# A change to a kernel

A Trainium2 kernel in Tile. Each change is traced through the code before it is run; then its result is given, and at the end why.

## The inputs

From the reference program:

~~~python
D_MODEL = 1024
BATCH = 1
SEQ = 512
DEPTH = 2
PLE_DIM = 256
Q_BLOCK = 128
RNN_WIDTH = 512
RNN_BLOCKS = 8
CONV_WIDTH = 4
LRU_C = 8.0
DSA_HEADS = 8
DSA_HEAD_DIM = 64
IDX_HEADS = 4
IDX_DIM = 64
DSA_TOPK_MAX = 256
MLA_HEADS = 16
MLA_Q_LORA = 512
MLA_KV_LORA = 256
MLA_NOPE = 64
MLA_ROPE = 32
MLA_V = 64
ROPE_BASE = 10000.0
D_FF = 4 * D_MODEL
DN_ALPHA = (2 * DEPTH) ** 0.25
DN_BETA = (8 * DEPTH) ** -0.25
LN_EPS = 1e-5
RMS_EPS = 1e-6
N_EVEN = (DEPTH + 1) // 2
N_ODD = DEPTH // 2
EVEN_SPLITS = (RNN_WIDTH, RNN_WIDTH, DSA_HEADS * DSA_HEAD_DIM, DSA_HEAD_DIM, DSA_HEAD_DIM,
               IDX_HEADS * IDX_DIM, IDX_DIM, IDX_HEADS)
EVEN_IN = sum(EVEN_SPLITS)
EVEN_MIX = RNN_WIDTH + DSA_HEADS * DSA_HEAD_DIM
MLA_DOWN = MLA_Q_LORA + MLA_KV_LORA + MLA_ROPE
MLA_MIX = MLA_HEADS * MLA_V
CTX_LEN = 256
GRID_W = 64
BLOCK = 128
WINDOW = 128
EPS = 1e-6
N_MOD = 6
D_FF_2 = 4 * D_MODEL
A_HEADS = 4
A_HEAD_DIM = D_MODEL // 8
A_WIDTH = A_HEADS * A_HEAD_DIM
B_HEADS = 8
def setup_inputs(seed=0):
    out = dict(first_inputs(seed))
    for name, value in second_inputs(seed + 1).items():
        if name != "x":
            out[name + "_2"] = value
    return out
def setup_inputs(seed=0):
    import zlib
    import numpy as np
    out = dict(_drawn_inputs(seed))
    spreads = {}
    factors = {'hy_conv_b': 6.707,
     'hy_ga_b': 8.0,
     'hy_gx_b': 8.0,
     'mla_q_norm': 8.0,
     'mla_kv_norm': 8.0,
     'norm1_g_2': 3.348,
     'mlstm_norm_g_2': 8.0,
     'swa_q_norm_g_2': 8.0,
     'swa_k_norm_g_2': 8.0,
     'swa_sink_2': 8.0,
     'c_q_norm_g_2': 8.0,
     'c_k_norm_g_2': 8.0}
    for name, (base, spread) in spreads.items():
        noise = np.random.default_rng([zlib.crc32(name.encode()), seed]).standard_normal(out[name].shape)
        drawn = base * np.exp(spread * noise) if base else spread * noise
        out[name] = __import__('jax').numpy.asarray(drawn.astype(out[name].dtype))
    for name, factor in factors.items():
        out[name] = (out[name] * factor).astype(out[name].dtype)
    return out
~~~

## The kernel

This version passes the check below. Parts that the changes do not touch are left out, as marked.

~~~python
# ... lines 1 to 5 stand in the diff
from concourse._compat import with_exitstack
F32 = mybir.dt.float32
F32R = mybir.dt.float32r
BF = mybir.dt.bfloat16
AF = mybir.ActivationFunctionType
ALU = mybir.AluOpType
PSUM = bass.MemoryType.PSUM
P = 128
D = 1024
S = 512
NT = 4
DFF = 4096
# ... lines 18 to 21 left out
class Net:
    def __init__(self, ctx, tc, a):
        self.tc, self.nc, self.a = tc, tc.nc, a
        pool = lambda **k: ctx.enter_context(tc.tile_pool(**k))
        self.cp = pool(name="const", bufs=1)
        self.rawp = pool(name="raw", bufs=2)
        self.wtp = pool(name="wt", bufs=11)
# ... lines 29 to 41 stand in the diff
        return self.rawp.tile(shape, F32, tag="raw", name=self.nm("raw"))
    def wt(self, shape):
        return self.wtp.tile(shape, F32R, tag="wt", name=self.nm("wt"))
    def xrow(self):
        return self.xp.tile([P, D], F32, tag="x", name=self.nm("x"))
    def act(self, shape, dt=F32R):
        return self.actp.tile(list(shape), dt, tag="act", name=self.nm("act"))
    def sm(self, shape, dt=F32, tag="s", bufs=8):
        return self.smp.tile(list(shape), dt, tag=tag, name=self.nm("sm"), bufs=bufs)
    def ps(self, tag, shape=(P, 512)):
        pool, bufs = self.pst[tag]
        return pool.tile(list(shape), F32, tag=tag, name=self.nm(tag), bufs=bufs)
# ... lines 54 to 63 stand in the diff
            if next(self.bg[0], None) is None:
                self.bg.pop(0)
    def drain(self):
# ... lines 67 to 74 stand in the diff
    def split(self, hi, lo, src, scale=None):
        nc = self.nc
        if scale is None:
            nc.scalar.copy(hi, src)
            nc.vector.tensor_tensor(lo, src, hi.bitcast(F32), op=ALU.subtract)
        else:
            nc.scalar.activation(hi, src, AF.Copy, scale=scale)
            nc.vector.scalar_tensor_tensor(lo, src, scale, hi.bitcast(F32), op0=ALU.mult, op1=ALU.subtract)
    def weight(self, pieces, cuts=()):
# ... lines 84 to 97 left out
        held = []
        for k0, k1, c0, c1 in parts:
            hi, lo = self.wt([P, k1 - k0, c1 - c0]), self.wt([P, k1 - k0, c1 - c0])
# ... lines 101 to 107 left out
        at.shape = (k, n)
        return at
    def mm3(self, ps, terms):
        seq = [(a, b) for a, _, b, _ in terms] + [(a, b) for a, _, _, b in terms] + [(a, b) for _, a, b, _ in terms]
        for i, (l, r) in enumerate(seq):
            self.nc.tensor.matmul(ps, lhsT=l, rhs=r, start=(i == 0), stop=(i == len(seq) - 1))
    def kview(self, w):
        return w.rearrange("(k p) n -> p k n", p=P)
    def bcast(self, t, vec):
        self.nc.sync.dma_start(t, bass.AP(tensor=vec.tensor, offset=vec.offset, ap=[[0, P], [1, vec.shape[0]]]))
        return t
    def new_xT(self, T=S, nk=8):
        return [[self.act([P, 4, T]) for _ in range(nk // 4)] for _ in range(2)]
    def xk(self, xT, k):
        return xT[0][k // 4][:, k % 4, :], xT[1][k // 4][:, k % 4, :]
    def to_T(self, row, xT, t, nk=8, c0=0):
        nc = self.nc
        for g in range(nk // 4):
            ps = self.ps("tp", [P, 4, P])
            for j in range(4):
                f = c0 + (g * 4 + j) * P
                nc.tensor.transpose(ps[:, j, :], row[:, f:f + P], self.ident)
            self.split(xT[0][g][:, :, t * P:(t + 1) * P], xT[1][g][:, :, t * P:(t + 1) * P], ps)
# ... lines 131 to 134 left out
    def layer_norm(self, row, g, b):
        nc = self.nc
        st = self.sm([P, 2, 6], tag="st", bufs=4)
# ... lines 138 to 141 left out
        rs = self.sm([P, 1])
# ... lines 143 to 145 left out
    def lin_fm(self, pieces, xT, T, evac, tiles=None):
        nk, n = pieces[0].shape[1], sum(p.shape[2] for p in pieces)
        tiles = tiles or [(c, P) for c in range(0, n, P)]
        w = self.weight(pieces, [c for c, _ in tiles[1:] if c % (1024 // nk) == 0])
        for i, (c, m) in enumerate(tiles):
            ps = self.ps("mm", [P, T])
            self.mm3(ps[:m], [(*w(k, c, c + m), *self.xk(xT, k)) for k in range(nk)])
            evac(i, ps)
    def lin_tmp(self, groups, xT, nt, evac):
        ws = [self.weight(p) for p in groups]
        n = ws[0].shape[1]
        for t in range(nt):
            ps = self.ps("mm", [P, n])
            sl = slice(t * P, (t + 1) * P)
            terms = []
            for k in range(4 * len(ws)):
                xh, xl = self.xk(xT, k)
                terms.append((xh[:, sl], xl[:, sl], *ws[k // 4](k % 4, 0, n)))
            self.mm3(ps, terms)
            evac(t, ps)
    def lin_tm(self, w, xT, nt, evac, nk=8, cols=((0, 512), (512, 1024))):
# ... lines 167 to 215 stand in the diff
        nc.sync.dma_start(self.ident, a["c_ident"])
        self.mhalf = self.const([P, 1], name="mhalf")
        nc.vector.memset(self.mhalf, -0.5)
        self.tri = self.const([P, P], name="tri")
        nc.gpsimd.dma_start(self.tri, a["c_tri"])
        self.identb, self.trib = self.const([P, P], BF, name="identb"), self.const([P, P], BF, name="trib")
        nc.vector.tensor_copy(self.identb, self.ident)
        nc.vector.tensor_copy(self.trib, self.tri)
    def first_block(self):
        nc, a = self.nc, self.a
        rows = []
        self.bg.append(self.ada_all())
        for t in range(NT):
            r = self.xrow()
# ... lines 230 to 246 stand in the diff
        g1, b1 = (self.bcast(tmp(n[-1], [P, D]), a[n][i]) for n in ("ln1_g", "ln1_b"))
        pTs = [self.ple_in(i, t, tmp) for t in range(NT)]
        hT = self.new_xT()
        def ev(h, t, ps):
            z = rows[t][:, h * 512:(h + 1) * 512]
            nc.vector.scalar_tensor_tensor(z, z, ALPHA, ps, op0=ALU.mult, op1=ALU.add)
            if h == 1:
                self.layer_norm(rows[t], g1, b1)
                self.to_T(rows[t], hT, t)
        self.lin_tm(w_out, mixT, NT, ev)
        wp, wpv = [None, None], self.kview(a["ple_w_proj"][i])
        def evg(h, t, ps):
            if wp[h] is None:
                wp[h] = self.weight([wpv[:, :, h * 512:(h + 1) * 512]])
            sl = slice(h * 512, (h + 1) * 512)
            th = tmp("th", bufs=2)
            nc.scalar.activation(th, ps, AF.Tanh, scale=0.5)
            pp = self.ps("mm")
            self.mm3(pp, [(pTs[t][0][:, k, :], pTs[t][1][:, k, :], *wp[h](k, 0, 512)) for k in range(2)])
            nc.vector.scalar_tensor_tensor(th, th, 1.0, pp, op0=ALU.add, op1=ALU.mult)
# ... lines 267 to 279 stand in the diff
        nc.sync.dma_start(pr, a["p"][i, 0, t * P:(t + 1) * P, :])
        ps = self.ps("tp", [P, 2, P])
        for j in range(2):
            nc.tensor.transpose(ps[:, j, :], pr[:, j * P:(j + 1) * P], self.ident)
        pT = [tmp("pT", [P, 2, P], 8, F32R) for _ in range(2)]
        self.split(pT[0], pT[1], ps, scale=0.5)
        return pT
    def hybrid(self, xT):
        nc, a = self.nc, self.a
        wv = self.kview(a["hy_w_in"][0])
        w = lambda c0, c1: wv[:, :, c0:c1]
        mixT = [[None, None], [None, None]]
        with self.scope("hy") as base:
# ... lines 293 to 295 left out
            with self.scope("idx") as tmp:
# ... lines 297 to 299 left out
                def ev(i, ps):
                    nc.scalar.copy(ikk[0:64, :], ps[0:64])
                    nc.vector.tensor_copy(ikk[64:128, :], ps[0:64])
                    nc.scalar.copy(iwT, ps[64:68])
                self.lin_fm([w(1920, 1988)], xT, S, ev, tiles=[(0, 68)])
                pw = self.ps("tp", [P, NT, 4])
# ... lines 306 to 312 left out
                def ev(i, ps):
                    nc.scalar.copy(kk[0:64, :], ps[0:64])
                    nc.vector.tensor_copy(kk[64:128, :], ps[0:64])
                    nc.scalar.copy(vT, ps[64:128])
                self.lin_fm([w(1536, 1664)], xT, S, ev)
                pv = self.ps("tp", [P, NT, 64])
# ... lines 319 to 353 left out
        for _ in range(16):
# ... lines 355 to 363 left out
        sm, rs = self.sm([P, 1]), self.sm([P, 1])
# ... lines 365 to 370 left out
        pt = [tmp(f"pt{e}", [P, NT, 4, P]) for e in range(2)]
# ... lines 372 to 383 left out
            pp = self.ps("tp", [P, NT, P])
# ... lines 385 to 388 left out
        po = self.ps("po", [P, 4, P])
# ... lines 390 to 393 left out
        sl = slice(t * P, (t + 1) * P)
# ... lines 395 to 401 left out
        pp = self.ps("tp", [P, 32])
# ... lines 403 to 420 left out
            def ev(i, ps):
                f = 2 * c + i
                xr, y = un[:, f, :], xc[:, f, :]
                nc.scalar.copy(xr, ps)
                nc.vector.tensor_scalar(y, xr, pm[:, 12 + f:13 + f], pm[:, 16 + f:17 + f], op0=ALU.mult, op1=ALU.add)
                for j in range(3):
                    d = 3 - j
                    nc.vector.scalar_tensor_tensor(y[:, d:], xr[:, :S - d], pm[:, 4 * j + f:4 * j + f + 1], y[:, d:],
                                                   op0=ALU.mult, op1=ALU.add)
            self.lin_fm([w(c * 256, c * 256 + 256)], xT, S, ev)
        for f in range(4):
            pa, px = self.ps("mm"), self.ps("mm")
# ... lines 433 to 450 left out
            def ev(i, ps):
                f = 2 * c + i
                y, u = tmp("r"), tmp("q")
                nc.scalar.copy(y, ps)
                nc.scalar.activation(u, ps, AF.Square)
                nc.vector.tensor_scalar(u, u, 0.044715, 1.0, op0=ALU.mult, op1=ALU.add)
                nc.vector.tensor_tensor(u, u, y, op=ALU.mult)
                nc.scalar.activation(u, u, AF.Tanh, scale=GELU_C)
                nc.vector.scalar_tensor_tensor(u, u, 1.0, y, op0=ALU.add, op1=ALU.mult)
                nc.vector.scalar_tensor_tensor(av[:, f, :], u, 0.5, xc[:, f, :], op0=ALU.mult, op1=ALU.mult)
            self.lin_fm([w(512 + c * 256, 768 + c * 256)], xT, S, ev)
        mixT[0][0], mixT[1][0] = self.act([P, 4, S]), self.act([P, 4, S])
# ... lines 463 to 531 left out
            pt = self.ps("tp", [P, 3, P])
# ... lines 533 to 546 left out
            ps = self.ps("mm")
# ... lines 548 to 550 left out
        def ev(i, ps):
            if i < 2:
                for e in range(2):
                    nc.scalar.activation(q[i][0:64, e, :], ps[e * 64:e * 64 + 64], AF.Copy, scale=sc)
                return
            qr, q2 = base("qr"), base("q2")
            nc.scalar.activation(qr, ps, AF.Copy, scale=sc)
            p2 = self.ps("mm")
            nc.tensor.matmul(p2, lhsT=sw, rhs=qr, start=True, stop=True)
            nc.vector.tensor_tensor(q2, p2, rc[:, 1, :], op=ALU.mult)
            nc.vector.tensor_tensor(qr, qr, rc[:, 0, :], op=ALU.mult)
            for j in range(4):
                nc.vector.tensor_tensor(q[j // 2][64:96, j % 2, :], qr[32 * j:32 * j + 32], q2[32 * j:32 * j + 32],
                                        op=ALU.add)
        self.lin_fm([uq[:, :, g * 384:(g + 1) * 384]], cqT, S, ev)
        for t in range(NT):
            ps = self.ps("mm", [P, 256])
# ... lines 568 to 571 left out
    def mla_pair(self, j, q, kk, v, mixT, tmp):
        nc = self.nc
        po = self.ps("po")
        self.tick(3)
        for t in range(NT):
            W = (t + 1) * P
            pts = []
            for e in range(2):
# ... lines 580 to 582 left out
                mn, nl = self.sm([P, 1]), tmp("nl", bufs=3)
                nc.vector.tensor_reduce(mn, ps[:, :W], axis=mybir.AxisListType.X, op=ALU.min)
                self.softmax_neg(nl[:, :W], ps[:, :W], mn)
                pp = self.ps("tp", [P, NT, P])
                for kb in range(t + 1):
                    nc.tensor.transpose(pp[:, kb, :], nl[:, kb * P:(kb + 1) * P], self.ident)
                pt = tmp("pt", [P, NT, P], 3)
                nc.scalar.copy(pt[:, :t + 1, :], pp[:, :t + 1, :])
                pts.append(pt)
            for kb in range(t + 1):
                for e in range(2):
                    nc.tensor.matmul(po[e * 64:e * 64 + 64, t * P:W], lhsT=v[kb][:, e * 64:e * 64 + 64],
                                     rhs=pts[e][:, kb, :], start=(kb == 0), stop=(kb == t))
        self.split(mixT[0][j // 4][:, j % 4, :], mixT[1][j // 4][:, j % 4, :], po)
    def ada_start(self, tmp):
        nc, a = self.nc, self.a
# ... lines 599 to 605 stand in the diff
        nc.scalar.copy(cx, pc)
        nc.scalar.activation(th, cx, AF.Tanh, scale=0.5)
        nc.vector.tensor_scalar(th, th, 1.0, 0.5, op0=ALU.add, op1=ALU.mult)
        for v in range(2):
# ... lines 610 to 618 stand in the diff
                yield from self.ada(l, sc, md[l], tmp)
    def ada(self, l, sc, md_dram, tmp):
        nc, a = self.nc, self.a
        wv = self.kview(a["ada_w_2"][l])
        def rows(tag, v, c):
            t = tmp(tag, [P, P])
            nc.gpsimd.dma_start(t, bass.AP(tensor=v.tensor, offset=v.offset + c * 512, ap=[[P, 4], [0, 32], [1, P]]))
            return t
        gain = {2: ("norm1_g_2", 0), 3: ("norm1_g_2", 1), 8: ("norm2_g_2", 0), 9: ("norm2_g_2", 1)}
        for c in range(12):
            bi = rows("bi", a["ada_b_2"][l], c)
            ps = self.ps("ad", [P, P])
            for k0 in range(0, 8, 2):
# ... lines 632 to 637 left out
                if k0 == 2:
                    yield True
            md = tmp("md", [P, P], 2)
            nc.vector.tensor_tensor(md, ps, bi, op=ALU.add)
            if c in gain:
                n, x = gain[c]
                nc.vector.scalar_tensor_tensor(md, md, 1.0, rows("gn", a[n][l], x), op0=ALU.add, op1=ALU.mult)
# ... lines 645 to 653 stand in the diff
        sh, g = self.mod_row(tmp("sh", [P, D]), mod, v, i), self.mod_row(tmp("g", [P, D]), mod, v, i + 1)
        for t, r in enumerate(rows):
            h = tmp("h", [P, D], 2)
            ms, rs = self.sm([P, 1]), self.sm([P, 1])
            nc.scalar.activation(h, r, AF.Square, accum_out=ms)
            self.rsqrt(rs, ms, 1.0 / D, 1e-6)
            nc.vector.scalar_tensor_tensor(h, r, rs[:, 0:1], g, op0=ALU.mult, op1=ALU.mult)
            nc.vector.tensor_tensor(h, h, sh, op=ALU.add)
            self.to_T(h, xT, t)
    def gated_out(self, rows, w, mixT, mod, v, tmp):
        nc = self.nc
        gt = self.mod_row(tmp("gate", [P, D]), mod, v, 2)
        def ev(h, t, ps):
            sl = slice(h * 512, (h + 1) * 512)
            y = tmp("y", bufs=2)
# ... lines 669 to 730 stand in the diff
                with self.scope("qkv") as tmp:
                    ngk, ngq, gbias = tmp("ngk", [P, 64]), tmp("ngq", [P, 64]), tmp("gb", [P, 16])
                    self.bcast(ngk, a["swa_k_norm_g_2"][0])
                    self.bcast(ngq, a["swa_q_norm_g_2"][0])
                    nc.vector.tensor_scalar(ngq, ngq, -0.125, None, op0=ALU.mult)
                    self.bcast(gbias, a["ab_gate_b_2"][0])
                    rope = None
                    if not ctx:
                        rope = tmp("rope", [P, NT, 2, 64])
                        nc.gpsimd.dma_start(rope, a["c_rope64"])
                    def ev_gk(t, ps):
                        nc.vector.tensor_tensor(gt[:, t, :], ps[:, 0:16], gbias, op=ALU.add)
                        y = tmp("ky", [P, P], 2)
                        self.head_norm(y.rearrange("p (h d) -> p h d", d=64), ps[:, 16:144], 2, 64, ngk,
                                       rope and rope[:, t], tmp)
                        pt = self.ps("tp", [P, P])
                        nc.tensor.transpose(pt, y, self.ident)
# ... lines 748 to 764 stand in the diff
                def ev_og(t, ps):
# ... lines 766 to 775 stand in the diff
                        nc.scalar.activation(kaT[:, f, :], ps, AF.Copy, scale=128 ** -0.5)
                        pt = self.ps("tp", [P, n, P])
                        for t in range(n):
# ... lines 779 to 796 stand in the diff
        self.rsqrt(rs, ms, 1.0 / d, eps)
        y = tmp("ny", bufs=2)[:, :n]
        nc.vector.tensor_tensor(v(y), v(ps), rs[:, :, None].to_broadcast([P, nh, d]), op=ALU.mult)
        gb = g[:, None, :].to_broadcast([P, nh, d])
        split = lambda x: x if len(out.shape) == 3 else x.rearrange("p (k j) d -> p k j d", k=2)
        if rope is None:
# ... lines 803 to 812 left out
        nc.vector.tensor_tensor(out, split(v(y)), split(v(z)), op=ALU.add)
    def gates(self, gt, n, st, ml):
        nc, a = self.nc, self.a
        T = n * P
        keep = {"g": ml("g_f", [P, n, 5, 36]), "b": ml("g_b", [P, n, 5, 4]), "cw": ml("cw", [P, 8, n])}
# ... lines 818 to 834 left out
                ps = self.ps("mm", [36, T])
# ... lines 836 to 871 left out
            pc = self.ps("tp", [P, 8, n])
# ... lines 873 to 875 left out
                pt = self.ps("tp", [P, 5, 36])
# ... lines 877 to 879 left out
            pb = self.ps("tp", [P, n, 5, 4])
# ... lines 881 to 888 left out
    def mlstm(self, qaT, kaT, ktok, va, og, tk, n, st, ctx, mixT, tmp):
        nc, a = self.nc, self.a
        T = n * P
# ... lines 892 to 895 left out
        for h in range(4):
# ... lines 897 to 903 left out
            for d in range(2):
                mb = self.ps("mb", [P, T])
# ... lines 906 to 909 left out
                E = tmp("E", [P, T], 2)
# ... lines 911 to 954 left out
            ms, rs = self.sm([P, n], tag="ms"), self.sm([P, n], tag="ms")
            sq = tmp("E", [P, T], 2).rearrange("p (c t) -> p c t", t=P)
            nc.scalar.activation(sq, x, AF.Square)
            nc.vector.tensor_reduce(ms, sq, axis=mybir.AxisListType.X, op=ALU.add)
            self.rsqrt(rs, ms, 1.0 / P, 1e-6)
# ... lines 960 to 965 stand in the diff
            self.split(mixT[0][0][:, h, :], mixT[1][0][:, h, :], pt.rearrange("p c t -> p (c t)"))
    def swa(self, qbT, st, n, ctx, mixT, tmp):
        nc, a = self.nc, self.a
        K, V = st["k"], st["v"]
# ... lines 970 to 977 stand in the diff
            elif t == 0:
                pieces, m0 = [(256, 512), (0, 256)], 384
            else:
                pieces, m0 = [(0, 256), (256 + (t - 1) * P, min(768, 256 + (t + 2) * P))], 0
            keys = [k for p in pieces for k in range(p[0], p[1], P)]
            W = len(keys) * P
            po = self.ps("mm", [P, 4, P])
            for kv in range(2):
                o = slice(kv * 64, kv * 64 + 64)
                ps_ = []
                for j in range(4):
                    h = kv * 4 + j
                    ps = self.ps("s2", [P, 1024])
                    x = 0
                    for k0, k1 in pieces:
                        while k0 < k1:
                            w = min(k1 - k0, 512 - x % 512)
# ... lines 995 to 1001 stand in the diff
                    nc.scalar.activation(p[:, :W], p[:, :W], AF.Exp, bias=mn, scale=-1.0, accum_out=sm)
                    nc.scalar.activation(es, ns[:, h:h + 1], AF.Exp, bias=mn, scale=-1.0)
                    nc.vector.tensor_tensor(sm, sm, es, op=ALU.add)
# ... lines 1005 to 1015 stand in the diff
            self.split(mixT[0][1][:, :, sl], mixT[1][1][:, :, sl], po)
    def c_keys(self, rows, hT, tmp, kT, vv, rope):
        nc, a = self.nc, self.a
        wv = self.kview(a["c_w_in_2"][0])
        gk = tmp("gk", [P, P])
        self.bcast(gk, a["c_k_norm_g_2"][0])
        def ev(t, ps):
            y = tmp("ky", [P, 256], 2)
            self.head_norm(y.rearrange("p (h d) -> p h d", d=P), ps[:, 0:256], 2, P, gk, rope and rope[:, t], tmp)
            pt = self.ps("tp", [P, 2, P])
            for j in range(2):
                nc.tensor.transpose(pt[:, j, :], y[:, j * P:(j + 1) * P], self.ident)
            sl = slice(t * P, (t + 1) * P)
# ... lines 1029 to 1075 stand in the diff
        nc = self.nc
        sl = slice(t * P, (t + 1) * P)
        ps_ = []
        for j in range(4):
            ps = self.ps("s2", [P, 1024])
            qh, ql = qT[0][k][:, j, sl], qT[1][k][:, j, sl]
            for x, kT in ((0, kl[0]), (512, kc[0])):
                self.mm3(ps[:, x:x + kT[0].shape[2]], [(qh, ql, kT[0][:, k, :], kT[1][:, k, :])])
            p, mn = tmp("p", [P, 768], 5), self.sm([P, 1])
# ... lines 1085 to 1087 left out
        po = self.ps("mm")
        for i in range(6):
            pp = self.ps("tp", [P, 4, P])
# ... lines 1091 to 1134 left out
    kv = np.asarray(inp["mla_w_ukv"])[0].reshape(256, 4, 4, 2, 64)
# ... lines 1136 to 1160 left out
~~~

## The check

Each version is built for the chip and then run in the instruction-level simulator with its race detector on. The run must end, and the outputs must be finite and agree with the reference within bounds. A version can fail by a data race, a semaphore race, a deadlock, NaN or inf, wrong values, a read of memory that it has not written, or a refusal by the build. The simulator fills memory that was never written with NaN and refuses most reads of bytes that still belong to an earlier tile. Tile gives a tile its slot at its first write; tiles of one tag take their slots in the order in which the code first writes them, while other ready work may be reordered; a deadlock over slots is found when the kernel is built.

## Change 1, to the kernel above

~~~diff
--- before.py
+++ after.py
@@ -1,5 +1,6 @@
+import copy
 import math
-from contextlib import ExitStack, contextmanager
+from contextlib import ExitStack, contextmanager, nullcontext
 import concourse.bass as bass
 import concourse.tile as tile
 from concourse import mybir
@@ -29,13 +30,13 @@
         self.xp = pool(name="x", bufs=4)
         self.actp = pool(name="act", bufs=8)
         self.smp = pool(name="sm", bufs=4)
-        self.n = 0
+        self.n, self.prefix, self.side = 0, "", "left"
         self.pst = {}
         self.bg = []
         self.dram = ctx.enter_context(tc.tile_pool(name="dram", bufs=1, space=bass.MemoryType.DRAM))
     def nm(self, s):
         self.n += 1
-        return f"{s}_{self.n}"
+        return f"{self.prefix}{s}_{self.n}"
     def const(self, shape, dt=F32, name="c"):
         return self.cp.tile(shape, dt, name=self.nm(name))
     def raw(self, shape):
@@ -54,10 +55,14 @@
     @contextmanager
     def psum(self, **bufs):
         old = dict(self.pst)
-        with self.tc.tile_pool(name=self.nm("ps"), bufs=1, space=PSUM) as p:
+        with self.tc.tile_pool(name=self.nm("ps"), bufs=1, space=PSUM, side=self.side) as p:
             self.pst.update({k: (p, b) for k, b in bufs.items()})
             yield
         self.pst = old
+    def background(self):
+        b = copy.copy(self)
+        b.prefix, b.side, b.pst = "b", "right", {}
+        return b
     def tick(self, n=1):
         while n > 0 and self.bg:
             n -= 1
@@ -67,8 +72,8 @@
         while self.bg:
             self.tick()
     @contextmanager
-    def scope(self, name, side="left"):
-        with self.tc.tile_pool(name=self.nm(name), bufs=1, side=side) as p:
+    def scope(self, name):
+        with self.tc.tile_pool(name=self.nm(name), bufs=1, side=self.side) as p:
             def tile_(tag, shape=(P, 512), bufs=1, dt=F32):
                 return p.tile(list(shape), dt, tag=tag, name=self.nm(tag), bufs=bufs)
             yield tile_
@@ -167,49 +172,66 @@
         wv = self.kview(w)
         for h, (c0, c1) in enumerate(cols):
             self.lin_tmp([[wv[:, g:g + 4, c0:c1]] for g in range(0, nk, 4)], xT, nt, lambda t, ps: evac(h, t, ps))
-    def mlp(self, w1, w2, xT, T, acc, tmp):
+    def mlp(self, w1, w2, streams, acc, tmp, ch=256, pace=0):
         nc = self.nc
         w1v, w2v = self.kview(w1), self.kview(w2)
-        nh = DFF // 512
+        nk = ch // P
         def up(c):
-            hid = [self.act([P, 4, T]) for _ in range(2)]
-            def ev(base):
-                def f(i, ps):
-                    r = tmp("r", [P, T], 2)
-                    nc.scalar.activation(r, ps, AF.Relu)
-                    nc.scalar.activation(hid[0][:, base + i, :], r, AF.Square)
-                    q = tmp("q", [P, T], 2)
-                    nc.vector.tensor_tensor(q, r, r, op=ALU.mult)
-                    nc.vector.tensor_tensor(hid[1][:, base + i, :], q, hid[0][:, base + i, :].bitcast(F32), op=ALU.subtract)
-                return f
-            for s in range(2):
-                c0 = c * 512 + s * 256
-                self.lin_fm([w1v[:, :, c0:c0 + 256]], xT, T, ev(2 * s))
+            hid = []
+            for _, T in streams:
+                if T != S:
+                    x = tmp("hid", [P, 2, nk, T], 2, F32R)
+                    hid.append((x[:, 0], x[:, 1]))
+                elif nk == 2:
+                    x = self.act([P, 2, nk, T])
+                    hid.append((x[:, 0], x[:, 1]))
+                else:
+                    hid.append((self.act([P, nk, T]), self.act([P, nk, T])))
+            def ev(x, i, ps, T):
+                r, q = tmp("r", [P, T], 2), tmp("q", [P, T])
+                nc.scalar.activation(r, ps, AF.Relu)
+                hi, lo = hid[x][0][:, i, :], hid[x][1][:, i, :]
+                nc.scalar.activation(hi, r, AF.Square)
+                nc.vector.tensor_tensor(q, r, r, op=ALU.mult)
+                nc.vector.tensor_tensor(lo, q, hi.bitcast(F32), op=ALU.subtract)
+            for c0 in range(0, ch, 256):
+                w = self.weight([w1v[:, :, c * ch + c0:c * ch + c0 + 256]], [P])
+                for i in range(2):
+                    for x, (xT, T) in enumerate(streams):
+                        ps = self.ps("mm", [P, T])
+                        self.mm3(ps, [(*w(k, i * P, i * P + P), *self.xk(xT, k)) for k in range(8)])
+                        ev(x, c0 // P + i, ps, T)
+            self.tick(pace)
             return hid
         def down(c, hid):
+            wv = w2v[:, c * nk:(c + 1) * nk, :]
+            if nk == 2:
+                w = self.weight([wv], [512])
             for h in range(2):
-                w = self.weight([w2v[:, c * 4:c * 4 + 4, h * 512:(h + 1) * 512]])
-                for t in range(T // P):
-                    ps = self.ps("mm")
-                    self.mm3(ps, [(hid[0][:, k, t * P:(t + 1) * P], hid[1][:, k, t * P:(t + 1) * P],
-                                   *w(k, 0, 512)) for k in range(4)])
-                    acc(h, t, ps, c)
+                h0 = h * 512
+                if nk != 2:
+                    w, h0 = self.weight([wv[:, :, h * 512:(h + 1) * 512]]), 0
+                for x, (_, T) in enumerate(streams):
+                    for t in range(T // P):
+                        ps = self.ps("mm")
+                        sl = slice(t * P, (t + 1) * P)
+                        self.mm3(ps, [(hid[x][0][:, k, sl], hid[x][1][:, k, sl], *w(k, h0, h0 + 512)) for k in range(nk)])
+                        acc(x, h, t, ps, c)
+            self.tick(pace)
         prev = None
-        for c in range(nh):
+        for c in range(DFF // ch):
             hid = up(c)
             if prev is not None:
                 down(c - 1, prev)
             prev = hid
-        down(nh - 1, prev)
+        down(DFF // ch - 1, prev)
     def run(self, out):
         self.setup()
-        with self.psum(mm=2, s=2, tp=2, po=1, ad=1):
+        with self.psum(mm=2):
             rows = self.first_block()
-            self.drain()
-        with self.psum(mm=2, tp=2):
             self.second_block(rows)
-        for t, r in enumerate(rows):
-            self.nc.sync.dma_start(out[0, t * P:(t + 1) * P, :], r)
+            for t, r in enumerate(rows):
+                self.nc.sync.dma_start(out[0, t * P:(t + 1) * P, :], r)
     def setup(self):
         nc, a = self.nc, self.a
         self.ident = self.const([P, P], name="ident")
@@ -230,17 +252,19 @@
             nc.sync.dma_start(r, a["x"][0, t * P:(t + 1) * P, :])
             rows.append(r)
         for i in range(2):
-            xT = self.new_xT()
-            for t in range(NT):
-                self.to_T(rows[t], xT, t)
-            if i == 0:
-                mixT = self.hybrid(xT)
-                w_out = a["hy_w_out"][0]
-            else:
-                mixT = self.mla(xT)
-                w_out = a["mla_w_out"][0]
-            with self.scope("post") as tmp:
-                self.post(i, rows, mixT, w_out, tmp)
+            with self.psum(s=2, tp=2, po=1):
+                xT = self.new_xT()
+                for t in range(NT):
+                    self.to_T(rows[t], xT, t)
+                mixT = self.mla(xT) if i else self.hybrid(xT)
+            with self.scope("post") as tmp, self.psum(tp=2, mm=3):
+                hT = self.post(i, rows, mixT, a["mla_w_out" if i else "hy_w_out"][0], tmp)
+            if i:
+                self.drain()
+                self.bg.append(self.context_mixer())
+            with self.scope("mlp") as tmp:
+                self.post_mlp(i, rows, hT, tmp)
+        self.drain()
         return rows
     def post(self, i, rows, mixT, w_out, tmp):
         nc, a = self.nc, self.a
@@ -267,13 +291,17 @@
             z = rows[t][:, sl]
             nc.vector.scalar_tensor_tensor(z, z, ALPHA, th, op0=ALU.mult, op1=ALU.add)
         self.lin_tm(a["ple_w_gate"][i], hT, NT, evg)
+        return hT
+    def post_mlp(self, i, rows, hT, tmp):
+        nc, a = self.nc, self.a
         g2, b2 = (self.bcast(tmp(n[-1], [P, D]), a[n][i]) for n in ("ln2_g", "ln2_b"))
-        def acc(h, t, ps, c):
+        ch = 256 if i else 512
+        def acc(x, h, t, ps, c):
             z = rows[t][:, h * 512:(h + 1) * 512]
             nc.vector.tensor_tensor(z, z, ps, op=ALU.add)
-            if c == DFF // 512 - 1 and h == 1:
+            if c == DFF // ch - 1 and h == 1:
                 self.layer_norm(rows[t], g2, b2)
-        self.mlp(a["mlp_w1"][i], a["mlp_w2"][i], hT, S, acc, tmp)
+        self.mlp(a["mlp_w1"][i], a["mlp_w2"][i], [(hT, S)], acc, tmp, ch, 1)
     def ple_in(self, i, t, tmp):
         nc, a = self.nc, self.a
         pr = tmp("pr", [P, 256])
@@ -599,7 +627,7 @@
         cr = tmp("cr", [16, P])
         nc.gpsimd.dma_start(cr[0:8], a["c_2"][0].rearrange("(k p) -> k p", p=P))
         nc.gpsimd.dma_start(cr[8:16], a["c_ctx_2"].rearrange("(k p) -> k p", p=P))
-        pc = self.ps("tp", [P, 16])
+        pc = self.ps("ad", [P, 16])
         nc.tensor.transpose(pc, cr, self.ident[0:16, 0:16])
         cx, th, sc = tmp("cx", [P, 16]), tmp("th", [P, 16]), tmp("sc", [P, 8, 32])
         nc.gpsimd.memset(sc, 0.0)
@@ -610,9 +638,11 @@
             nc.vector.tensor_tensor(sc[:, :, v], th[:, 8 * v:8 * v + 8], cx[:, 8 * v:8 * v + 8], op=ALU.mult)
         return sc
     def ada_all(self):
+        return self.background().ada_both(self)
+    def ada_both(self, top):
         md = [self.dram.tile([2, 12, 4, P], F32, name=self.nm("mod")) for _ in range(2)]
-        self.mods = [m.rearrange("v c j n -> v (c j n)") for m in md]
-        with self.scope("ada", "right") as tmp:
+        top.mods = [m.rearrange("v c j n -> v (c j n)") for m in md]
+        with self.scope("ada") as tmp, self.psum(ad=1):
             sc = self.ada_start(tmp)
             yield True
             for l in range(2):
@@ -645,9 +675,9 @@
             for j in range(4):
                 nc.gpsimd.dma_start(md_dram[:, c, j, :], md[32 * j:32 * j + 2])
             yield True
-    def mod_row(self, t, mod, v, i):
-        src = mod[v, i * D:(i + 1) * D]
-        self.nc.gpsimd.dma_start(t, bass.AP(tensor=src.tensor, offset=src.offset, ap=[[0, P], [1, D]]))
+    def mod_row(self, t, mod, v, i, c0=0, n=D):
+        src = mod[v, i * D + c0:i * D + c0 + n]
+        self.nc.gpsimd.dma_start(t, bass.AP(tensor=src.tensor, offset=src.offset, ap=[[0, P], [1, n]]))
         return t
     def modulate(self, rows, mod, v, i, xT, tmp):
         nc = self.nc
@@ -669,62 +699,77 @@
             nc.vector.tensor_tensor(y, ps, gt[:, sl], op=ALU.mult)
             nc.vector.tensor_tensor(rows[t][:, sl], rows[t][:, sl], y, op=ALU.add)
         self.lin_tm(w, mixT, len(rows), ev)
-    def gated_mlp(self, l, rows, mod, v):
-        nc, a = self.nc, self.a
-        n = len(rows)
-        hT = self.new_xT(T=n * P)
-        with self.scope("mod") as tmp:
-            self.modulate(rows, mod, v, 3, hT, tmp)
-        with self.scope("mlp") as tmp:
-            gt = self.mod_row(tmp("gate", [P, D]), mod, v, 5)
-            ys = [tmp("ys", [P, D], n) for _ in range(n)]
-            def acc(h, t, ps, c):
+    def gated_mlp(self, l, rows, crow=None):
+        nc, a = self.nc, self.a
+        mod = self.mods[l]
+        streams, held = [], [rows] + ([crow] if crow else [])
+        with self.scope("mod") as tmp, self.psum(tp=2):
+            for v, rs in enumerate(held):
+                hT = self.new_xT(T=len(rs) * P)
+                self.modulate(rs, mod, v, 3, hT, tmp)
+                streams.append((hT, len(rs) * P))
+        ch = 256 if crow else 512
+        with self.scope("mlp") as tmp, self.psum(mm=4):
+            ys = [[tmp(f"ys{v}", [P, D], len(rs)) for _ in rs] for v, rs in enumerate(held)]
+            gt = {}
+            def acc(v, h, t, ps, c):
                 sl = slice(h * 512, (h + 1) * 512)
-                y = ys[t][:, sl]
+                y = ys[v][t][:, sl]
                 if c == 0:
                     nc.scalar.copy(y, ps)
                 else:
                     nc.vector.tensor_tensor(y, y, ps, op=ALU.add)
-                if c == DFF // 512 - 1:
-                    nc.vector.tensor_tensor(y, y, gt[:, sl], op=ALU.mult)
-                    nc.vector.tensor_tensor(rows[t][:, sl], rows[t][:, sl], y, op=ALU.add)
-            self.mlp(a["mlp_w1_2"][l], a["mlp_w2_2"][l], hT, n * P, acc, tmp)
+                if c == DFF // ch - 1:
+                    if (v, h) not in gt:
+                        gt[v, h] = self.mod_row(tmp("gate", bufs=2), mod, v, 5, h * 512, 512)
+                    nc.vector.tensor_tensor(y, y, gt[v, h], op=ALU.mult)
+                    nc.vector.tensor_tensor(held[v][t][:, sl], held[v][t][:, sl], y, op=ALU.add)
+            self.mlp(a["mlp_w1_2"][l], a["mlp_w2_2"][l], streams, acc, tmp, ch)
+    def context_mixer(self):
+        self.keep_pool = self.tc.tile_pool(name="keep", bufs=1, side="right")
+        self.keep = self.keep_pool.__enter__()
+        self.cx_dram = self.dram.tile([2, P, D], F32, name="cx")
+        return self.background().context_mix(self)
+    def context_mix(self, top):
+        nc, a = self.nc, self.a
+        keep = lambda n, shape: self.keep.tile(shape, F32, tag=n, name=n)
+        st = top.st = {"C": keep("C", [P, 8, 129]), "m": keep("m0", [36, 1]), "k": keep("kbT", [P, 256 + S]),
+                       "v": keep("vb", [P, 6, P])}
+        nc.vector.memset(st["m"], 0.0)
+        with self.psum(mm=1, tp=1):
+            yield from self.ab_layer(None, self.mods[0], 1, st, True)
     def second_block(self, rows):
         nc, a = self.nc, self.a
-        mods = self.mods
-        if True:
-            with self.scope("ckv") as keep:
-                with self.scope("cx") as cx:
-                    crow = []
-                    for t in range(2):
-                        r = cx("c", [P, D], 2)
-                        nc.sync.dma_start(r, a["ctx_2"][0, t * P:(t + 1) * P, :])
-                        crow.append(r)
-                    st = self.ab_layer(crow, mods[0], 1, None, keep)
-                    self.gated_mlp(0, crow, mods[0], 1)
-                    kv = self.c_keys_ctx(crow, mods[1], keep)
-                self.ab_layer(rows, mods[0], 0, st, keep)
-                self.gated_mlp(0, rows, mods[0], 0)
-                self.c_layer(rows, mods[1], kv)
-                self.gated_mlp(1, rows, mods[1], 0)
-    def ab_layer(self, rows, mod, v, st, keep):
-        nc, a = self.nc, self.a
-        n = len(rows)
+        for _ in self.ab_layer(rows, self.mods[0], 0, self.st, False):
+            pass
+        self.keep_pool.__exit__(None, None, None)
+        with self.scope("cx") as cx:
+            crow = self.context_rows(cx)
+            self.gated_mlp(0, rows, crow)
+            self.c_layer(rows, crow)
+        self.gated_mlp(1, rows)
+    def context_rows(self, tmp, src=None):
+        rows = []
+        for t in range(2):
+            r = tmp("c", [P, D], 2)
+            self.nc.sync.dma_start(r, self.cx_dram[t] if src is None else src[t * P:(t + 1) * P, :])
+            rows.append(r)
+        return rows
+    def ab_layer(self, rows, mod, v, st, ctx):
+        nc, a = self.nc, self.a
+        n = 2 if ctx else NT
         T = n * P
-        ctx = st is None
-        hT = self.new_xT(T=T)
-        with self.scope("mod") as tmp:
-            self.modulate(rows, mod, v, 0, hT, tmp)
-        wv = self.kview(a["ab_w_in_2"][0])
-        halves = lambda c0, c1: [[wv[:, g:g + 4, x:y] for x, y in zip(c0, c1)] for g in (0, 4)]
-        if ctx:
-            st = {"C": keep("C", [P, 8, 129]), "m": keep("m0", [36, 1]), "k": keep("kbT", [P, 256 + S]),
-                  "v": keep("vb", [P, 6, P])}
-            nc.vector.memset(st["m"], 0.0)
-        k0 = 0 if ctx else 2
-        qbT, og = self.act([P, 4, T], F32), self.act([P, n, 512], F32)
-        if True:
+        with self.psum(tp=2) if not ctx else nullcontext():
+            hT = self.new_xT(T=T)
+            with self.scope("mod") as tmp:
+                self.modulate(self.context_rows(tmp, a["ctx_2"][0]) if ctx else rows, mod, v, 0, hT, tmp)
+            yield True
+            wv = self.kview(a["ab_w_in_2"][0])
+            halves = lambda c0, c1: [[wv[:, g:g + 4, x:y] for x, y in zip(c0, c1)] for g in (0, 4)]
+            k0 = 0 if ctx else 2
             with self.scope("ml") as ml:
+                mine = lambda nm, shape: ml(nm, shape) if ctx else self.act(shape, F32)
+                qbT, og = mine("qbT", [P, 4, T]), mine("og", [P, n, 512])
                 va, ktok = ml("va", [P, n, 4, 129]), ml("ktok", [P, n, 512])
                 nc.gpsimd.memset(va[:, :, :, 128:129], 1.0)
                 gt = ml("gt", [P, n, 16])
@@ -748,17 +793,21 @@
                         nc.scalar.copy(st["k"][:, (k0 + t) * P:(k0 + t + 1) * P], pt)
                         nc.scalar.copy(st["v"][:, k0 + t, :], ps[:, 144:272])
                     self.lin_tmp(halves((2048, 2576), (2064, 2832)), hT, n, ev_gk)
+                    yield True
                     def ev_qb(t, ps):
-                        y = tmp("qy", [P, 4, 2, 64], 2)
+                        y = tmp("qy", [P, 4, 2, 64])
                         self.head_norm(y.rearrange("p j k d -> p k j d"), ps, 8, 64, ngq, rope and rope[:, t], tmp)
                         pt = self.ps("tp", [P, 4, P])
                         for j in range(4):
                             nc.tensor.transpose(pt[:, j, :], y[:, j].rearrange("p k d -> p (k d)"), self.ident)
                         nc.scalar.copy(qbT[:, :, t * P:(t + 1) * P], pt)
                     self.lin_tmp(halves((2064,), (2576,)), hT, n, ev_qb)
+                    yield True
                 tk = self.gates(gt, n, st, ml)
+                yield True
                 self.lin_tmp(halves((1024,), (1536,)), hT, n, lambda t, ps: nc.scalar.copy(
                     va[:, t, :, 0:128], ps.rearrange("p (h d) -> p h d", d=P)))
+                yield True
                 gh = ml("gh")
                 self.bcast(gh, a["mlstm_norm_g_2"][0])
                 nc.vector.tensor_scalar(gh, gh, 0.5, None, op0=ALU.mult)
@@ -766,10 +815,12 @@
                     nc.scalar.activation(og[:, t, :], ps, AF.Tanh, scale=0.5)
                     nc.vector.scalar_tensor_tensor(og[:, t, :], og[:, t, :], 1.0, gh, op0=ALU.add, op1=ALU.mult)
                 self.lin_tmp(halves((1536,), (2048,)), hT, n, ev_og)
-                qaT, kaT = self.act([P, 4, T], F32), self.act([P, 4, T], F32)
+                yield True
+                qaT, kaT = mine("qaT", [P, 4, T]), mine("kaT", [P, 4, T])
                 for c in range(2):
                     self.lin_fm([wv[:, :, c * 256:c * 256 + 256]], hT, T,
                                 lambda i, ps: nc.scalar.copy(qaT[:, 2 * c + i, :], ps))
+                    yield True
                 for c in range(2):
                     def ev_ka(i, ps):
                         f = 2 * c + i
@@ -779,18 +830,28 @@
                             nc.tensor.transpose(pt[:, t, :], kaT[:, f, t * P:(t + 1) * P], self.ident)
                         nc.scalar.copy(ktok[:, :, f * P:(f + 1) * P], pt)
                     self.lin_fm([wv[:, :, 512 + c * 256:768 + c * 256]], hT, T, ev_ka)
+                    yield True
                 mixT = self.new_xT(T=T)
                 with self.scope("rec") as tmp, self.psum(qk=1, mb=1, ab=2):
-                    self.mlstm(qaT, kaT, ktok, va, og, tk, n, st, ctx, mixT, tmp)
-            with self.scope("swa") as tmp, self.psum(s2=2):
-                self.swa(qbT, st, n, ctx, mixT, tmp)
+                    yield from self.mlstm(qaT, kaT, ktok, va, og, tk, n, st, ctx, mixT, tmp)
+                if ctx:
+                    with self.scope("swa") as tmp, self.psum(s2=2):
+                        yield from self.swa(qbT, st, n, ctx, mixT, tmp)
+            if not ctx:
+                with self.scope("swa") as tmp, self.psum(s2=2):
+                    yield from self.swa(qbT, st, n, ctx, mixT, tmp)
         with self.scope("out") as tmp:
+            if ctx:
+                rows = self.context_rows(tmp, a["ctx_2"][0])
             self.gated_out(rows, a["ab_w_out_2"], mixT, mod, v, tmp)
-        return st
+            if ctx:
+                for t in range(n):
+                    nc.sync.dma_start(self.cx_dram[t], rows[t])
+        yield True
     def head_norm(self, out, ps, nh, d, g, rope, tmp, eps=1e-6):
         nc = self.nc
         n = nh * d
-        sq, ms, rs = tmp("sq", bufs=2)[:, :n], self.sm([P, nh], tag="ms"), self.sm([P, nh], tag="ms")
+        sq, ms, rs = tmp("sq")[:, :n], self.sm([P, nh], tag="ms"), self.sm([P, nh], tag="ms")
         v = lambda x: x.rearrange("p (h d) -> p h d", d=d)
         nc.scalar.activation(sq, ps, AF.Square)
         nc.vector.tensor_reduce(ms, v(sq), axis=mybir.AxisListType.X, op=ALU.add)
@@ -960,6 +1021,7 @@
             for c in range(n):
                 nc.vector.scalar_tensor_tensor(x[:, c, :], x[:, c, :], rs[:, c:c + 1], og[:, c, h * P:(h + 1) * P],
                                                op0=ALU.mult, op1=ALU.mult)
+            yield True
             pt = self.ps("tp", [P, n, P])
             for c in range(n):
                 nc.tensor.transpose(pt[:, c, :], x[:, c, :], self.ident)
@@ -970,8 +1032,9 @@
         ns = tmp("ns", [P, 8])
         self.bcast(ns, a["swa_sink_2"][0])
         nc.vector.tensor_scalar(ns, ns, -1.0, None, op0=ALU.mult)
-        mk = tmp("mk", [P, 896])
-        nc.gpsimd.dma_start(mk, a["c_swamask"])
+        mw = 256 if ctx else 896
+        mk = tmp("mk", [P, mw])
+        nc.gpsimd.dma_start(mk, a["c_swamask"][:, 0:mw])
         for t in range(n):
             if ctx:
                 pieces, m0 = [(0, 256)], 0
@@ -995,7 +1058,7 @@
                             nc.tensor.matmul(ps[:, x:x + w], lhsT=qbT[o, j, t * P:(t + 1) * P], rhs=K[o, k0:k0 + w],
                                              start=True, stop=True)
                             x, k0 = x + w, k0 + w
-                    p, mn = tmp("p", [P, 640], 5), self.sm([P, 1])
+                    p, mn = tmp("p", [P, 256 if ctx else 640], 5), self.sm([P, 1])
                     nc.vector.tensor_tensor_reduce(out=p[:, :W], in0=ps[:, :W], in1=mk[:, m0:m0 + W], scale=1.0,
                                                    scalar=ns[:, h:h + 1], op0=ALU.add, op1=ALU.min, accum_out=mn)
                     sm, es, rs = self.sm([P, 1]), self.sm([P, 1]), self.sm([P, 1])
@@ -1005,11 +1068,12 @@
                     nc.vector.reciprocal(rs, sm)
                     nc.vector.tensor_scalar(p[:, :W], p[:, :W], rs[:, 0:1], None, op0=ALU.mult)
                     ps_.append(p)
+                yield True
                 for i, k in enumerate(keys):
                     pp = self.ps("tp", [P, 4, P])
                     for j in range(4):
                         nc.tensor.transpose(pp[:, j, :], ps_[j][:, i * P:(i + 1) * P], self.ident)
-                    pt = tmp("pt", [P, 4, P], 3)
+                    pt = tmp("pt", [P, 4, P], 2)
                     nc.scalar.copy(pt, pp)
                     nc.tensor.matmul(po[o], lhsT=V[:, k // P, o], rhs=pt, start=(i == 0), stop=(i == len(keys) - 1))
             sl = slice(t * P, (t + 1) * P)
@@ -1029,47 +1093,43 @@
             self.split(kT[0][:, :, sl], kT[1][:, :, sl], pt)
             self.split(vv[0][:, t, :], vv[1][:, t, :], ps[:, 256:512])
         self.lin_tmp([[wv[:, g:g + 4, 1024:1536]] for g in (0, 4)], hT, len(rows), ev)
-    def c_keys_ctx(self, rows, mod, keep):
-        kT = [keep(f"ck{i}", [P, 2, 256], dt=F32R) for i in range(2)]
-        vv = [keep(f"cv{i}", [P, 2, 256], dt=F32R) for i in range(2)]
-        hT = self.new_xT(T=256)
-        with self.scope("mod") as tmp:
-            self.modulate(rows, mod, 1, 0, hT, tmp)
-        with self.scope("ckc") as tmp:
-            self.c_keys(rows, hT, tmp, kT, vv, None)
-        return kT, vv
-    def c_layer(self, rows, mod, kv):
-        nc, a = self.nc, self.a
-        hT = self.new_xT()
-        with self.scope("mod") as tmp:
-            self.modulate(rows, mod, 0, 0, hT, tmp)
-        with self.scope("c") as base:
-            kl = ([base(f"lk{i}", [P, 2, S], dt=F32R) for i in range(2)],
-                  [base(f"lv{i}", [P, NT, 256], dt=F32R) for i in range(2)])
-            with self.scope("cq") as tmp:
-                rope = tmp("rope", [P, NT, 2, P])
-                nc.gpsimd.dma_start(rope, a["c_rope128"])
-                self.c_keys(rows, hT, tmp, *kl, rope)
-                gq = tmp("gq", [P, P])
-                self.bcast(gq, a["c_q_norm_g_2"][0])
-                nc.vector.tensor_scalar(gq, gq, -(128 ** -0.5), None, op0=ALU.mult)
-                wv = self.kview(a["c_w_in_2"][0])
-                qT = self.new_xT()
-                for h in range(2):
-                    def ev(t, ps):
-                        y = tmp("qy", bufs=2)
-                        self.head_norm(y.rearrange("p (h d) -> p h d", d=P), ps, 4, P, gq, rope[:, t], tmp)
-                        pt = self.ps("tp", [P, 4, P])
-                        for j in range(4):
-                            nc.tensor.transpose(pt[:, j, :], y[:, j * P:(j + 1) * P], self.ident)
-                        sl = slice(t * P, (t + 1) * P)
-                        self.split(qT[0][h][:, :, sl], qT[1][h][:, :, sl], pt)
-                    self.lin_tmp([[wv[:, g:g + 4, h * 512:(h + 1) * 512]] for g in (0, 4)], hT, NT, ev)
-            mixT = self.new_xT()
-            with self.scope("cat") as tmp, self.psum(s2=2):
-                for t in range(NT):
-                    for k in range(2):
-                        self.c_attend(t, k, qT, kv, kl, mixT, tmp)
+    def c_layer(self, rows, crow):
+        nc, a = self.nc, self.a
+        mod = self.mods[1]
+        hTs = []
+        with self.psum(tp=2):
+            with self.scope("mod") as tmp:
+                for v, rs in ((1, crow), (0, rows)):
+                    hTs.append(self.new_xT(T=len(rs) * P))
+                    self.modulate(rs, mod, v, 0, hTs[-1], tmp)
+            with self.scope("c") as base:
+                kc, kl = (([base(f"k{i}{n}", [P, 2, n * P], dt=F32R) for i in range(2)],
+                           [base(f"v{i}{n}", [P, n, 256], dt=F32R) for i in range(2)]) for n in (2, NT))
+                with self.scope("cq") as tmp:
+                    rope = tmp("rope", [P, NT, 2, P])
+                    nc.gpsimd.dma_start(rope, a["c_rope128"])
+                    self.c_keys(crow, hTs[0], tmp, *kc, None)
+                    self.c_keys(rows, hTs[1], tmp, *kl, rope)
+                    gq = tmp("gq", [P, P])
+                    self.bcast(gq, a["c_q_norm_g_2"][0])
+                    nc.vector.tensor_scalar(gq, gq, -(128 ** -0.5), None, op0=ALU.mult)
+                    wv = self.kview(a["c_w_in_2"][0])
+                    qT = self.new_xT()
+                    for h in range(2):
+                        def ev(t, ps):
+                            y = tmp("qy", bufs=2)
+                            self.head_norm(y.rearrange("p (h d) -> p h d", d=P), ps, 4, P, gq, rope[:, t], tmp)
+                            pt = self.ps("tp", [P, 4, P])
+                            for j in range(4):
+                                nc.tensor.transpose(pt[:, j, :], y[:, j * P:(j + 1) * P], self.ident)
+                            sl = slice(t * P, (t + 1) * P)
+                            self.split(qT[0][h][:, :, sl], qT[1][h][:, :, sl], pt)
+                        self.lin_tmp([[wv[:, g:g + 4, h * 512:(h + 1) * 512]] for g in (0, 4)], hTs[1], NT, ev)
+                mixT = self.new_xT()
+                with self.scope("cat") as tmp, self.psum(s2=2):
+                    for t in range(NT):
+                        for k in range(2):
+                            self.c_attend(t, k, qT, kc, kl, mixT, tmp)
         with self.scope("out") as tmp:
             self.gated_out(rows, a["c_w_out_2"], mixT, mod, 0, tmp)
     def c_attend(self, t, k, qT, kc, kl, mixT, tmp):
~~~

### Trace

1. Hunks in order.
 - Imports, `prefix`, `side`, `background()`: a shallow copy with its own names, own `pst` and side "right". The pools `wtp`, `rawp`, `actp`, `smp` stay the same objects.
 - `psum` and `scope` take `side=self.side`.
 - `mlp`: takes `streams`, chunk `ch` and `pace`. `hid` is one act tile `[P, 2, nk, T]` when `nk == 2` and T is 512, and comes from `tmp` for other T.
 - `run`, `first_block`: PSUM pools are opened per phase, and `post_mlp` is split from `post`. `context_mixer` goes on `bg` before the second `post_mlp`.
 - `ada_start`, `ada_all`, `mod_row`: tag "ad", a `top` argument, column ranges.
 - `gated_mlp`: rows and context rows in one pass, `mm=4`.
 - `context_mix`, `second_block`, `ab_layer`: a generator; `qbT`, `og`, `qaT`, `kaT` move to scope `ml` for the context.
 - `head_norm`, `mlstm`, `swa`: buffer counts, yields, a narrower mask.
 - `c_layer`: context and main keys together.

2. PSUM banks, 8 in all. In `first_block` the outer `mm=2` plus `s=2, tp=2, po=1` plus the background's `ad=1` make 8. `post` has 2 + 2 + 3 + 1 = 8. During `post_mlp(1)` the foreground holds 2. The context holds `mm=1, tp=1` and then either `qk=1, mb=1, ab=2` or `s2=2`. An "s2" tile is `[P, 1024]` F32, two banks, so two of them take 4. The peak is 2 + 2 + 4 = 8. The main `ab_layer` has 2 + 2 + 4 = 8, and the joint MLP has 2 + 4 = 6. `c_layer` with "s2" reaches 2 + 2 + 4 = 8. The Trainium skill gives 8 banks of 2 KiB per partition. The counts fit.

3. Do the pools nest properly on the right side? `ada_both` has ended by `self.drain()` at the latest, which closes its scope and its `ad` pool before `context_mixer` opens `keep`. The context scopes sit above `keep`. They end by the drain at the end of `first_block` at the latest, and `keep_pool.__exit__` comes after the main `ab_layer`. Last in, first out holds.

4. Are new names written before they are read? `top.mods` is set at the first `next`, and the drain precedes `self.mods[0]`. `top.st` is set inside `context_mix`, drained before `second_block` reads `self.st`. `cx_dram` is written at the end of the context's `ab_layer`, before `context_rows(cx)` reads it. The `"gate"` half row is fetched at `(v, h)` not in `gt`, before its multiply. These close.

5. The small tiles shared through `smp`: in `swa` the yield comes after `ps_.append(p)`, when `sm`, `es` and `rs` have had their last use. In `mlstm` the yield follows the multiply that reads `rs`. No "s" or "ms" tile is held across those yields by the printed lines.

6. The act pool: `self.actp = pool(name="act", bufs=8)`, one tag "act", 8 slots whatever the shape. `new_xT` makes `nk // 4` tiles for each of two parts, so 4 act tiles, also for T=256. The hunk offsets on either side of `new_xT` are both +5 and no hunk touches it.

7. `post_mlp(0)`: `hT` holds 4. With `ch=512`, `hid` takes two act tiles, and `hid` and `prev` are live together: 4 + 2 + 2 = 8. The background there is `ada`, whose printed lines take no act tile. This fits exactly.

8. `post_mlp(1)`: `hT` holds 4. With `ch=256`, each `hid` is one tile and two are live, so 6 alone. What does the background add? The first `self.tick(pace)`, after `up(0)`, enters `context_mix`, and `hT = self.new_xT(T=T)` asks for 4 more. Demand is 4 + 1 + 4 = 9 after `up(0)`. Three context tiles get slots and the fourth waits.

9. Can that fourth be served? It is ahead of hid1 in first-write order, and needs hid0 to be released by `down(0)`. `up(1)` fills two "mm" tiles, and the Relu moves them into the two "r" slots without needing hid1, so "mm" frees and `down(0)` can run. The fourth context tile then takes hid0's slot. All 8 slots are now 4 foreground `hT` and 4 context `hT`.

10. Now hid1 waits. Foreground `hT` is read until `up(15)`. Context `hT` is read up to the second `ev_ka` pass. The yields before that are modulate, gk, qb, gates, va, og, two for qa and one for the first ka, so it ends in the tenth tick. There are two ticks a chunk, so this is around chunk 5 of 16 in the code.

11. Can the context get there while hid1 waits? Both "r" tiles of `up(1)` are held, because the Square into hid1 cannot write. `up(2)` fills the two "mm" slots and its Relu finds no "r". `down(1)` has its weights loaded and waits for hid1. The weights come from one tag "wt" with 11 slots, first written in code order. By the cuts (`[P]` for up, `[512]` for down) with hi and lo, each phase seems to take 4 tiles, though the lines of `weight` that form the parts are left out. Then `down(1)` holds 4, `up(3)` holds 4 with no "mm" slot, and `down(2)` needs 4 more: 12 against 11. Context weights emitted after these cannot be written, so context `hT` is never released. The cycle is hid1, context `hT`, "wt", `down(1)`, hid1. It rests partly on unseen part sizes.

12. An independent place, free of that dependence: `gated_mlp(0, rows, crow)`. The loop over `held` calls `new_xT` for rows (4 tiles) and for crow (4 tiles), and both go into `streams`. That is 8 of 8. `ch` is 256, so for T=512 `hid` asks `self.act([P, 2, nk, T])`, the ninth; only the T=256 `hid` comes from `tmp`.

13. Could one of the 8 be released first? Every `up(c)`, c = 0 to 15, reads `self.xk(xT, k)` for k = 0 to 7 from both streams, so each of the 8 tiles is read until `up(15)`. The first `ev` with x=0 in `up(0)` must write `hid[0][0]` by the Square, and no slot is free. "r" at `[P, T]` has 2 buffers; the first stays held by that Square. The two streams' r tiles in `up(0)` fill both slots, and the next Relu, for i=1, waits for the first. "mm" with 4 slots then fills with unevacuated tiles, so the matmuls of `up(1)` onward stop and `up(15)` is never reached. hid0 waits for `hT`, `hT` waits for `up(15)`, and `up(15)` waits for hid0 through "r" and "mm". The cycle holds for any order of ready work.

14. Another place, `c_layer`: two `hT` make 8, and `qT` is requested after `c_keys(crow, ...)` has ended the context's 4 reads, so 8 again. `mixT` follows the last read of `hTs[1]`. It closes. The SBUF total cannot be formed, because several tile shapes are left out.

15. Weighing. PSUM counts, pool nesting and the first writers close. The act tag does not: 9 live tiles for 8 slots in the joint gated MLP on every schedule, and very probably already in `post_mlp(1)` with the context in the background. A space refusal is possible but no line shows it. The forecast is a slot deadlock found at the build.

Verdict before the run: it deadlocks (chance of passing: 4 in 100).

### Result

The version deadlocked.

~~~text
DeadlockException: Deadlock detected!
Tile q_1750_9109 (needed by I-9112, InstTensorTensor from kernel.py::195) is waiting for a slot of tag 'q' of pool 'mlp_1724' (bufs=1); all of that tag's slots are held by q_1747_9078.
Tile act_1739_9041 (needed by I-9080, InstActivation from kernel.py::194) is waiting for a slot of tag 'act' of pool 'act' (bufs=8); all of that tag's slots are held by act_1618_8193, act_1619_8194, act_1620_8195, act_1621_8196, bact_1725_8979, bact_1726_8980, bact_1727_8981, bact_1728_8982.
Tile r_1771_9455 (needed by I-9457, InstActivation from kernel.py::192) is waiting for a slot of tag 'r' of pool 'mlp_1724' (bufs=2); all of that tag's slots are held by r_1746_9077, r_1749_9108.
Tile braw_1851_9829 (needed by I-9830, InstDMACopy from kernel.py::94) is waiting for a slot of tag 'raw' of pool 'raw' (bufs=2); all of that tag's slots are held by braw_1843_9691, raw_1790_9754.
Tile bwt_1847_9698 (needed by I-9700, InstTensorTensor from kernel.py::84) is waiting for a slot of tag 'wt' of pool 'wt' (bufs=11); all of that tag's slots are held by bwt_1839_9683, bwt_1840_9684, bwt_1841_9687, bwt_1842_9688, bwt_1844_9693, bwt_1845_9694, bwt_1846_9697, wt_1777_9609, wt_1778_9610, wt_1779_9613, wt_1780_9614.
Tile bmm_1849_9727 (needed by I-9728, InstMatmult from kernel.py::118) is waiting for a slot of tag 'mm' of pool 'bps_1724' (bufs=1); all of that tag's slots are held by bmm_1848_9701.
Tile bmb_1952_10757 (needed by I-10758, InstMatmult from kernel.py::968) is waiting for a slot of tag 'mb' of pool 'bps_1902' (bufs=1); all of that tag's slots are held by bmb_1939_10721.
If the tiles on a line above must be live at the same time, raise bufs= for their tag or give some of them another tag.
  line 1217, in kernel: with tile.TileContext(nc) as tc:
~~~

## Trying a fix

Steps 8 to 11 found it: `act_1739` is hid1, and the 8 "act" slots hold `act_1618` to `act_1621` (foreground `hT`) and `bact_1725` to `bact_1728` (context `hT`). Step 12's joint MLP overcommits likewise. Each T=256 `new_xT` must occupy two slots instead of four.

~~~diff
--- before.py
+++ after.py
@@ -123,5 +123,8 @@
         return t
     def new_xT(self, T=S, nk=8):
-        return [[self.act([P, 4, T]) for _ in range(nk // 4)] for _ in range(2)]
+        if T == S:
+            return [[self.act([P, 4, T]) for _ in range(nk // 4)] for _ in range(2)]
+        xs = [self.act([P, nk // 4, 4, T]) for _ in range(2)]
+        return [[x[:, g] for g in range(nk // 4)] for x in xs]
     def xk(self, xT, k):
         return xT[0][k // 4][:, k % 4, :], xT[1][k // 4][:, k % 4, :]
~~~

A packed `[P, 2, 4, 256]` tile has 8 KiB per partition, like `[P, 4, 512]`, so the pool does not grow. Both MLPs then need 4 + 2 + 2 = 8 slots. In `c_layer`, `hTs[1]` and `qT` make 8 once the context tiles are released. Later context tiles follow their predecessors' last reads. The views keep the indexing of `xk` and `to_T`. What remains is a hidden fault: the unseen space total, or values and races that the deadlock kept from running. Chance of passing: 77 in 100.

The patched version passed the check.

The run confirms that one edit in `new_xT` cures the fault for the check, in `post_mlp(1)` and in the joint MLP, within `bufs=8`; it was not run on a chip. "must occupy two slots" is too strong: more slots or another tag could also serve, if space allows. Given up is separate release: both 4-k groups of a T=256 part now share a slot. The background context and the joint MLP remain.

## Why change 1 failed

The rule: a wait for a slot never ends when every slot of a tag is held by a tile whose release depends on the waiter. It follows from Tile's fixed slots per tag, each held until its tile's last access. Before the change, context and main rows ran one after the other, so each MLP needed four `hT` and four `hid` tiles, 8 in all.

On a chip. The build stops while the instructions are being ordered, so no program exists and nothing reaches a chip.

The trace in hindsight. Steps 8 to 11 reached the reported cycle, with step 11 reaching "wt".

Step 11 is false in its "wt" count. "`up(3)` holds 4 with no "mm" slot, and `down(2)` needs 4 more": the holders are seven context tiles and four foreground tiles, 7 + 4 = 11, and `bwt_1847` would be the twelfth. By the tile numbers these context weights come after `down(1)` and before `up(3)`, and seven of them had their slots, so "Context weights emitted after these cannot be written" misplaces them. The closing chain holds. It rested on left-out part sizes, which the message bears out as four for `down(1)`.

Steps 12 and 13 name a second fault, 8 `hT` tiles plus `hid` in `gated_mlp`. The first build stopped with the earlier cycle in its message, so no run showed this one alone. The patched version has 4 + 2 + 2 = 8 there and passed.

To carry over. When a background generator shares tile pools with the foreground, add up the live tiles of each shared tag at every tick, and follow whether the background's release of one tag needs slots of another that the stalled foreground holds. Without a background, count the same way where one loop keeps the tiles of several streams live, as the joint MLP does: a cycle can close there too.
